# A change to a kernel

A Trainium2 kernel in raw Bass. Each change is traced through the code before it is run; then its result is given, and at the end why.

## The inputs

From the reference program:

~~~python
D_MODEL = 1024
BATCH = 1
SEQ = 512
DEPTH = 2
DEC_BATCH = 1
DEC_SEQ = 32
PAST_LEN = 512
CHUNK = 64
Q_BLOCK = 128
N_EVEN = (DEPTH + 1) // 2
N_ODD = DEPTH // 2
A_WIDTH = D_MODEL // 2
A_QK_DIM = 64
A_V_DIM = 2 * A_QK_DIM
A_HEADS = A_WIDTH // A_V_DIM
B_WIDTH = D_MODEL // 2
B_DK = 128
B_HEADS = B_WIDTH // B_DK
B_DV = B_WIDTH // B_HEADS
C_WIDTH = D_MODEL
C_DK = 128
C_DV = 128
C_HEADS = C_WIDTH // C_DK
CONV_W = 4
D_FF = 2816
EVEN_PROJ = 3 * A_WIDTH + 4 * B_WIDTH
ODD_PROJ = 4 * C_WIDTH + 2 * C_HEADS
NORM_EPS = 1e-6
DIFF_NORM_EPS = 1e-5
kernel_name = 'hybrid_streaming_encoder_step'
~~~

The reference program's inputs, by name, type and shape:

~~~text
x_prompt: float32 [1, 512, 1024]
x_sample: float32 [1, 32, 1024]
cache_attn_k: float32 [1, 1, 512, 4, 2, 64]
cache_attn_v: float32 [1, 1, 512, 4, 128]
state_hgrn: float32 [1, 1, 4, 128, 128]
state_delta: float32 [1, 1, 8, 128, 128]
cache_conv: float32 [1, 1, 3, 3072]
ffn1_norm: float32 [2, 1024]
ffn1_w_in: float32 [2, 1024, 5632]
ffn1_w_out: float32 [2, 2816, 1024]
mix_norm: float32 [2, 1024]
ffn2_norm: float32 [2, 1024]
ffn2_w_in: float32 [2, 1024, 5632]
ffn2_w_out: float32 [2, 2816, 1024]
even_w_in: float32 [1, 1024, 3584]
diff_lambda: float32 [1, 4, 64]
diff_norm: float32 [1, 128]
hgrn_lb_logits: float32 [2, 512]
hgrn_norm: float32 [1, 128]
even_w_out: float32 [1, 1024, 1024]
odd_w_in: float32 [1, 1024, 4112]
conv_w: float32 [1, 4, 3072]
delta_A_log: float32 [1, 8]
delta_dt_bias: float32 [1, 8]
delta_norm: float32 [1, 128]
odd_w_out: float32 [1, 1024, 1024]
final_norm: float32 [1024]
~~~

## The kernel

This version passes the check below. Parts that the changes do not touch are left out, as marked.

~~~python
import math
from contextlib import ExitStack
import numpy as np
import concourse.bass as bass
from concourse import mybir
F32 = mybir.dt.float32
F32R = mybir.dt.float32r
I32 = mybir.dt.int32
ACT = mybir.ActivationFunctionType
ALU = mybir.AluOpType
AX_X = mybir.AxisListType.X
ds = bass.ds
P = 128
D = 1024
KT = D // P
SEQ = 512
DEC = 32
T = SEQ + DEC
TH = T // 2
PAST = 512
FF = 2816
FT = FF // P
UW = 256
FJ = FF // UW
PLAIN_PARTS = ((0, 8),)
OUT_PARTS = ((0, 8), (8, 16), (16, 22))
HEADS = 4
BLK = 128
NB = SEQ // BLK
LEVELS = 7
DEC_LEVELS = 5
CONV = 4
PADT = (CONV - 1) + SEQ + (CONV - 1) + DEC
NEG = -1.0e30
# ... lines 35 to 39 left out
        self.sem = ctx.enter_context(nc.semaphore(name))
        self.credit = credit
    def at(self, count):
        value = count + self.credit
        return max(value, 0) if isinstance(value, int) else value
# ... lines 45 to 48 left out
        self.sem, self.credit = sem, credit
def level_masks():
# ... lines 51 to 53 left out
    for l in range(LEVELS):
        half = 1 << l
        out[:, l, :] = (s // (2 * half) == t // (2 * half)) & ((s // half) % 2 == 0) & ((t // half) % 2 == 1)
    return out
def constants():
# ... lines 59 to 63 left out
    ks = np.arange(PAST + DEC)[None, :]
# ... lines 65 to 74 left out
    return {
        "c_hmask": hmask.reshape(P, LEVELS * HEADS * 64),
        "c_ident": np.eye(P, dtype=np.float32),
        "c_levels": np.concatenate([masks[:, 0:1], masks[:, 1:2].transpose(2, 1, 0), masks[:, 2:]], 1).reshape(P, LEVELS * P),
        "c_alibi": alibi.astype(np.float32),
# ... lines 80 to 85 stand in the diff
    def __init__(self, nc, start, end):
        self.nc, self.at, self.end = nc, start, end
    def buf(self, name, shape, dt=F32):
        size = 4 * int(np.prod(shape[1:]))
        where = self.at
        self.at += (size + 31) // 32 * 32
        assert self.at <= self.end, f"{name}: {self.at - self.end} bytes too many"
        return self.nc.alloc_sbuf_tensor_at(name, shape, dt, offset=where)
def program(nc, io, stop_after=None):
    with ExitStack() as ctx:
        build(nc, ctx, io)
def build(nc, ctx, io):
    def sb(name, shape, dt=F32):
        return ctx.enter_context(nc.sbuf_tensor(name, shape, dt))
    passed = {eng.engine: ctx.enter_context(nc.semaphore(f"passed_{name}"))
              for name, eng in (("act", nc.scalar), ("pool", nc.gpsimd), ("dve", nc.vector), ("pe", nc.tensor))}
    def set_apart(eng):
        eng.sem_inc(passed[eng.engine], 1)
    def sig(name, credit=0):
        return Sig(ctx, nc, name, credit)
    def again(first, count):
# ... lines 107 to 114 stand in the diff
    ones = sb("ones", [P, P])
    COLS = 7 * KT + 7 * 24 + 8 + 3
    cols = sb("cols", [P, COLS])
    eps = sb("eps", [P, 2])
# ... lines 119 to 121 left out
    ps = ctx.enter_context(nc.psum_tensor("ps", [P, 8, 512], F32))
# ... lines 123 to 127 left out
    def rows_split(dve, row, done):
# ... lines 129 to 131 left out
        nc.vector.tensor_tensor(row_parts[32:32 + r, :], row, row_parts[0:r, :].bitcast(F32), ALU.subtract).then_inc(done.sem, 1)
    def halves(slot):
        return ps[:, 2 * slot:2 * slot + 2, 0:TH]
    def two(ap):
# ... lines 136 to 141 stand in the diff
    xh = base.buf("xh", [P, KT, T], F32R)
    xl = base.buf("xl", [P, KT, T], F32R)
    norm_end = base.at
    arena = Overlay(nc, base.at, top)
# ... lines 146 to 160 left out
    mixh = mixer.buf("mixh", [P, KT, T], F32R)
# ... lines 162 to 170 left out
    kn = av.buf("kn", [P, NB, P])
# ... lines 172 to 202 left out
    db = dv.buf("db", [P, 24, T])
# ... lines 204 to 209 left out
    gcol = dv.buf("gcol", [P, NB + 1, 8])
    ngamc = dv.buf("ngamc", [P, NB + 1, 8])
# ... lines 212 to 214 left out
    pre = [dv_in.buf(f"pre{s}", [P, PADT]) for s in range(2)]
# ... lines 216 to 220 left out
    dlev = dm.buf("dlev", [P, LEVELS, P])
    gate_at = Overlay(nc, arena.at, top)
    dgate = gate_at.buf("dgate", [P, KT, T])
# ... lines 224 to 233 left out
    dw_ = Overlay(nc, norm_at.at, norm_end)
    both = lambda where, name: [where.buf(f"{name}{g}", [P, HEADS, BLK]) for g in range(2)]
# ... lines 236 to 245 left out
    sdec = both(dv_blk, "sdec")
    sprompt = both(dv_blk, "sprompt")
    dr, dvv = dX, dZ
# ... lines 249 to 254 stand in the diff
    final = Overlay(nc, arena.at, top)
    yout = [final.buf(f"yout{s}", [P, D]) for s in range(5)]
    final_n = Overlay(nc, norm_at.at, norm_end)
    yt = final_n.buf("yt", [P, KT, T])
    ycol = final_n.buf("ycol", [P, 8])
    raw_loaded = [sig(f"raw_loaded{s}") for s in range(2)]
    hi_done = sig("hi_done", 2)
    lo_done = sig("lo_done", 2)
    unit_done = sig("unit_done", 2)
# ... lines 264 to 272 left out
    x_ready = sig("x_ready")
# ... lines 274 to 288 left out
    res_psum = sig("res_psum")
# ... lines 290 to 367 left out
    dl_state_in = sig("dl_state_in")
# ... lines 369 to 379 left out
    dl_qk = sig("dl_qk")
# ... lines 381 to 391 left out
    dl_r = sig("dl_r")
    dl_vp = sig("dl_vp")
    dl_v = sig("dl_v")
    dl_o = again(hg_o, NB + 1)
    dl_oc = again(hg_oc, NB + 1)
# ... lines 397 to 402 left out
    dl_og = again(hg_og, NB + 1)
    dl_hi = again(hg_hi, NB + 1)
    dl_lo = again(hg_lo, NB + 1)
# ... lines 406 to 411 stand in the diff
    y_scaled = sig("y_scaled")
# ... lines 413 to 416 left out
    FFN_UNITS = 2 * FJ + 12
    U_FFN = [0, FFN_UNITS + 18, 2 * FFN_UNITS + 18, 3 * FFN_UNITS + 38]
    U_EVEN = FFN_UNITS
    U_ODD = 3 * FFN_UNITS + 18
# ... lines 421 to 434 left out
    def mm3(pe_out, slot, k, c, rh, rl, rk, first, last):
        w_hi = wh[slot][:, k, c * P:(c + 1) * P]
        w_lo = wl[slot][:, k, c * P:(c + 1) * P]
# ... lines 438 to 482 left out
    def ffn_in_pe(pe, f, n):
        u0 = U_FFN[f]
        def pair(j):
            for s in range(2):
                u = u0 + 2 * j + s
                pe.wait_ge(lo_done.sem, lo_done.at(u + 1))
                for c in range(2):
                    if s == 0:
                        pe.wait_ge(gate_scaled.sem, gate_scaled.at(2 * FJ * f + 2 * j + c - 1))
                    else:
                        if c == 1:
                            pe.wait_ge(rms_ready.sem, rms_ready.at(n + 1))
                        pe.wait_ge(h_made.sem, h_made.at(2 * FJ * f + 2 * j + c - 1))
                    if isinstance(j, int):
                        slot_free(pe, n, 2 * s + c)
                    for k in range(KT):
                        if s == 0 and c == 0:
                            pe.wait_ge(xl_ready.sem, xl_ready.at(8 * n + k + 1))
                        last = mm3(2 * s + c, s, k, c, xh, xl, k, k == 0, k == KT - 1)
                        if k == KT - 1 and c == 0:
                            last.then_inc((gate_psum if s == 0 else up_psum).sem, 1)
                    if isinstance(j, int) and s == 0 and c == 0:
                        stats_pe(pe, n)
                last.then_inc(unit_done.sem, 1)
# ... lines 507 to 509 left out
    def ffn_in_act(act, f, n):
        u0, g0 = U_FFN[f], 2 * FJ * f
        def pair(j):
            split_hi(act, u0 + 2 * j + 1, 1)
            if isinstance(j, int):
                stats_act(act, n)
            for c in range(2):
                act.wait_ge(gate_scaled.sem, gate_scaled.at(g0 + 2 * j + c + 1))
                set_apart(act)
                nc.scalar.activation(gbuf[c][:], gbuf[c][:], ACT.Silu).then_inc(gate_silu.sem, 1)
            split_hi(act, u0 + 2 * j + 2, 0)
            for c in range(2):
                act.wait_ge(h_made.sem, h_made.at(g0 + 2 * j + c + 1))
                set_apart(act)
                nc.scalar.activation(tile(hh, 2 * j + c), sq[c][:], ACT.Copy).then_inc(hh_ready.sem, 1)
# ... lines 525 to 535 left out
    def ffn_in_dve(dve, f, n):
        u0, g0 = U_FFN[f], 2 * FJ * f
        def pair(j):
            split_lo(dve, u0 + 2 * j + 1, 1)
            if isinstance(j, int):
                stats_dve(dve, n)
                dve.wait_ge(rstd_ready.sem, rstd_ready.at(n + 1))
            for c in range(2):
                if c == 0:
                    dve.wait_ge(gate_psum.sem, gate_psum.at(FJ * f + j + 1))
                else:
                    dve.wait_ge(unit_done.sem, unit_done.at(u0 + 2 * j + 1))
                nc.vector.tensor_tensor(two(gbuf[c][:]), halves(c), two(rstd[:]), ALU.mult).then_inc(gate_scaled.sem, 1)
            split_lo(dve, u0 + 2 * j + 2, 0)
            for c in range(2):
                dve.wait_ge(gate_rstd.sem, gate_rstd.at(g0 + 2 * j + c + 1))
                if c == 0:
                    dve.wait_ge(up_psum.sem, up_psum.at(FJ * f + j + 1))
                else:
                    dve.wait_ge(unit_done.sem, unit_done.at(u0 + 2 * j + 2))
                nc.vector.tensor_tensor(two(sq[c][:]), halves(2 + c), two(gbuf[c][:]), ALU.mult).then_inc(h_made.sem, 1)
            for c in range(2):
                dve.wait_ge(hh_ready.sem, hh_ready.at(g0 + 2 * j + c + 1))
                nc.vector.tensor_tensor(tile(hl, 2 * j + c), sq[c][:], tile(hh, 2 * j + c).bitcast(F32),
                                        ALU.subtract).then_inc(hl_ready.sem, 1)
# ... lines 561 to 568 stand in the diff
                    u = u0 + 2 * len(parts) * jj + step
                    slot = step % 2
                    pe.wait_ge(lo_done.sem, lo_done.at(u + 1))
# ... lines 572 to 581 left out
                    for c in range(2):
                        if i == 0:
                            pe.wait_ge(x_ready.sem, x_ready.at(8 * n + 4 * jj + 2 * q + c - 3))
                        for k in range(early, k1):
                            if jj == 0 and q == 0 and c == 0:
                                src_ready(pe, k)
                            last = mm3(2 * q + c, slot, k - k0, c, rh, rl, k, k == 0, k == parts[-1][1] - 1)
# ... lines 589 to 617 stand in the diff
                if c == 0:
                    dve.wait_ge(res_psum.sem, res_psum.at(4 * o + 2 * jj + q + 1))
                else:
                    dve.wait_ge(unit_done.sem, unit_done.at(u0 + len(parts) * (2 * jj + q + 1)))
                nc.vector.scalar_tensor_tensor(out=two(tile(x, m)), in0=halves(2 * q + c), scalar=scale,
                                               in1=two(tile(x, m)), op0=ALU.mult, op1=ALU.add).then_inc(x_ready.sem, 1)
            if final:
                for c in range(2):
                    m = 4 * jj + 2 * q + c
                    dve.wait_ge(x_ready.sem, x_ready.at(8 * n + m + 1))
                    nc.vector.tensor_scalar(yt[:, m, :], x[:, m, :], gain(6, m), None, ALU.mult).then_inc(y_scaled.sem, 1)
# ... lines 629 to 638 stand in the diff
                    pair(jj, q, False)
    def hidden_ready(f):
        return lambda pe, k: pe.wait_ge(hl_ready.sem, hl_ready.at(2 * FJ * f + k + 1))
    def stream(sp, u, slot, dst, src):
        sp.wait_ge(lo_done.sem, lo_done.at(u - 1))
        sp.dma_start(dst, src).then_inc(raw_loaded[slot].sem, 16)
    def stream_ffn(sp, f, w_in, w_out):
        u0 = U_FFN[f]
# ... lines 647 to 651 left out
        with sp.Fori(0, 2) as jj:
            for q in range(2):
                for i, (k0, k1) in enumerate(OUT_PARTS):
                    step = 3 * q + i
                    stream(sp, u0 + 2 * FJ + 6 * jj + step, step % 2, raw[step % 2][:, 0:k1 - k0, :],
                           wo[:, k0:k1, ds(UW * (2 * jj + q), UW)])
    def stream_plain(sp, u0, w, n_pairs, col=lambda j: 2 * UW * j):
# ... lines 659 to 820 left out
        ks, vs = att[:, 4 + h, :], att[:, 8 + h, :]
# ... lines 822 to 1087 left out
        def bank(self, i, m, rows=None):
            return ps[0:rows or self.n, i, 0:HEADS * m].rearrange("p (h t) -> p h t", h=HEADS)
# ... lines 1090 to 1185 left out
        def state(k, hg, old, new, bank):
            if old is not None:
                dve.wait_ge(hg_tot.sem, hg_tot.at(hg.lev(hg.levels - 1)))
                dve.wait_ge(hg_state.sem, hg_state.at(k - 1))
                if hg.a == SAMPLE:
                    dve.wait_ge(hg_o.sem, hg_o.at(hg.turn))
                nc.vector.tensor_tensor(new[:], old[:], hg.total(hg.levels).broadcast_to([P, HEADS, P]), ALU.mult).then_inc(hg_half.sem, 1)
                dve.wait_ge(hg_half.sem, hg_half.at(k - 1))
                dve.wait_ge(hg_up.sem, hg_up.at(k))
                nc.vector.tensor_tensor(new[:], new[:], hg.bank(bank, P, P), ALU.add).then_inc(hg_state.sem, 1)
            else:
                dve.wait_ge(hg_up.sem, hg_up.at(k))
                nc.vector.tensor_copy(new[:], hg.bank(bank, P, P)).then_inc(hg_state.sem, 1)
# ... lines 1199 to 1321 left out
    GB = NB + 1
# ... lines 1323 to 1588 left out
    class DBlock:
# ... lines 1590 to 1594 left out
        def e(self, g):
            return 2 * self.b + g + 1
# ... lines 1597 to 1609 left out
        def rows(self, kind, g):
# ... lines 1611 to 1616 left out
    GROUPS = range(2)
    def bank(g, i, n, rows=P):
        return ps[0:rows, 4 * g + i, 0:HEADS * n].rearrange("p (h t) -> p h t", h=HEADS)
    ODD_GAIN = cols[:, G3 + 2:G3 + 3]
    def onorm_root(act, dp):
        act.wait_ge(dl_oss.sem, dl_oss.at(dp.e(1)))
        nc.scalar.activation(ort[0:dp.n, dp.b, :], oss[0:dp.n, dp.b, :], ACT.Sqrt, scale=1.0 / P,
                             bias=eps[0:dp.n, 0:1]).then_inc(dl_ort.sem, 1)
# ... lines 1625 to 1640 left out
    def onorm_lo(dve, dp, g):
        dve.wait_ge(dl_hi.sem, dl_hi.at(dp.e(g)))
        nc.vector.scalar_tensor_tensor(out=dp.heads(dlo, g), in0=gst[g][:, :, 0:dp.n], scalar=ODD_GAIN,
                                       in1=dp.heads(mixh, g).bitcast(F32), op0=ALU.mult, op1=ALU.subtract).then_inc(dl_lo.sem, 1)
    def onorm_turn(pe, dp, g):
        pe.wait_ge(dl_on.sem, dl_on.at(dp.e(g)))
# ... lines 1647 to 1652 stand in the diff
            act.wait_ge(dl_gam.sem, dl_gam.at(dl.e(g)))
            act.wait_ge(dl_s.sem, dl_s.at(dl.before(g)))
            act.wait_ge(dl_kq.sem, dl_kq.at(dl.before(g)))
            act.wait_ge(dl_w1.sem, dl_w1.at(dl.e(g)))
            nc.scalar.activation(egam[g][:, :, 0:n], bank(g, 2, n), ACT.Exp).then_inc(dl_eg.sem, 1)
# ... lines 1658 to 1660 left out
        for g in GROUPS:
            act.wait_ge(dl_vt.sem, dl_vt.at(dl.e(g)))
            nc.scalar.activation(dvn[g][0:n], bank(g, 3, P, n), ACT.Copy).then_inc(dl_vn.sem, 1)
        for g in GROUPS:
            act.wait_ge(dl_kt.sem, dl_kt.at(dl.e(g)))
            act.wait_ge(dl_w2.sem, dl_w2.at(dl.e(g)))
# ... lines 1667 to 1675 stand in the diff
                    act.wait_ge(dl_ut.sem, dl_ut.at(dl.lez(l - 1, g)))
                    nc.scalar.activation(dU[g][0:n, :, 0:n], bank(g, 2, n, n), ACT.Copy).then_inc(dl_uc.sem, 1)
                if 1 < l < dl.levels:
                    act.wait_ge(dl_z.sem, dl_z.at(dl.lev(l, g)))
# ... lines 1680 to 1690 stand in the diff
        for g in GROUPS:
            act.wait_ge(dl_o.sem, dl_o.at(dl.e(g)))
            nc.scalar.activation(dl.rows(2, g), bank(g, 1, P, n), ACT.Copy).then_inc(dl_oc.sem, 1)
        for g in GROUPS:
            act.wait_ge(dl_oc.sem, dl_oc.at(dl.e(g)))
            act.wait_ge(dl_ks.sem, dl_ks.at(dl.e(g)))
            nc.scalar.activation(dl.rows(1, g), dl.rows(2, g), ACT.Square).then_inc(dl_osq.sem, 1)
    def delta_pool(pool, dl):
# ... lines 1699 to 1711 left out
        eye = ident[0:n, 0:n].unsqueeze(1).broadcast_to([n, HEADS, n])
# ... lines 1713 to 1728 left out
    def delta_dve(dve, dl, dp):
# ... lines 1730 to 1735 left out
        eye = ident[0:n, 0:n].unsqueeze(1).broadcast_to([n, HEADS, n])
# ... lines 1737 to 1746 left out
        def first_x(g):
            dve.wait_ge(dl_z.sem, dl_z.at(dl.lev(0, g)))
            nc.vector.tensor_tensor(dX[g][0:n, :, 0:n], eye, bank(g, 0, n, n), ALU.subtract).then_inc(dl_xu.sem, 1)
        strict(0)
        level0(0)
        strict(1)
# ... lines 1753 to 1764 stand in the diff
                nc.vector.tensor_tensor(dX[g][0:n, :, 0:n], dX[g][0:n, :, 0:n], bank(g, 0, n, n), ALU.subtract).then_inc(dl_xu.sem, 1)
            if l == 1:
# ... lines 1767 to 1769 left out
                for g in GROUPS:
                    nc.vector.tensor_tensor(dW[g][0:n, :, 0:n], bank(g, 1, n, n), dW[g][0:n, :, 0:n], ALU.mult).then_inc(dl_qk.sem, 1)
            if dp and l == scale:
                onorm_scale(dve, dp)
            for g in GROUPS:
                if dp and l == gates[g]:
# ... lines 1776 to 1781 stand in the diff
            dve.wait_ge(dl_ut.sem, dl_ut.at(dl.lez(dl.levels - 1, g)))
            nc.vector.tensor_tensor(dr[g][0:n], dvn[g][0:n], bank(g, 3, P, n), ALU.subtract).then_inc(dl_r.sem, 1)
# ... lines 1784 to 1790 left out
    def delta_pe(pe, dl, dp):
# ... lines 1792 to 1828 left out
        for l in range(1, dl.levels):
            for g in GROUPS:
# ... lines 1831 to 1835 left out
                pe.wait_ge(dl_xu.sem, dl_xu.at(dl.lev(l - 1, g)))
# ... lines 1837 to 1843 stand in the diff
            if l == dl.levels - 2:
                for g in GROUPS:
                    if dp:
                        pe.wait_ge(dl_og.sem, dl_og.at(dp.e(g)))
# ... lines 1848 to 1852 left out
            for g in GROUPS:
# ... lines 1854 to 1858 left out
                    pe.wait_ge(dl_uc.sem, dl_uc.at(dl.lez(l - 1, g)))
# ... lines 1860 to 1865 stand in the diff
            pe.wait_ge(dl_r.sem, dl_r.at(dl.e(g)))
# ... lines 1867 to 1869 left out
            ins.then_inc(dl_vp.sem, 1)
# ... lines 1871 to 1876 stand in the diff
            ins.then_inc(dl_o.sem, 1)
# ... lines 1878 to 1880 left out
    def odd_act(act, n):
# ... lines 1882 to 1885 left out
        act.wait_ge(unit_done.sem, unit_done.at(U_ODD + 16))
# ... lines 1887 to 1902 stand in the diff
        act.wait_ge(dl_stored.sem, dl_stored.at(64))
    def odd_dve(dve, n):
# ... lines 1905 to 1907 left out
        for g in GROUPS:
# ... lines 1909 to 1917 stand in the diff
        for g in GROUPS:
            onorm_gate(dve, last, g)
        for g in GROUPS:
            onorm_lo(dve, last, g)
    def odd_pool(pool):
        for i in range(16):
# ... lines 1924 to 1926 left out
            nc.gpsimd.tensor_tensor(l2x[i % 2][:], db[:, i, :], db[:, i, :], ALU.mult).then_inc(l2_full.sem, 1)
            pool.wait_ge(l2_sq.sem, l2_sq.at(i + 1))
            pool.wait_ge(l2_full.sem, l2_full.at(i + 1))
            pool.wait_ge(l2_psum.sem, l2_psum.at(max(0, i // 2 - 1)))
# ... lines 1931 to 1938 stand in the diff
        pe.wait_ge(l2_done.sem, l2_done.at(16))
# ... lines 1940 to 1953 stand in the diff
        for m in range(KT):
            nc.tensor.transpose(ps[:, 6, 7 * m:7 * m + 7], rows_gain[:, m * P:(m + 1) * P], ident[0:7, 0:7])
# ... lines 1956 to 2002 left out
    def output_pe(pe, n):
        def rows(b, r):
# ... lines 2005 to 2028 left out
    def output_act(act, n):
# ... lines 2030 to 2034 left out
        for i, (b, r) in enumerate(YB[0::2]):
            act.wait_ge(y_psum.sem, y_psum.at(b + 1))
            nc.scalar.activation(yout[b][0:r, :].rearrange("p (a n) -> p a n", a=2), y_banks(b, r), ACT.Copy,
                                 scale=ycol[0:r, b:b + 1]).then_inc(y_act.sem, 1)
# ... lines 2039 to 2065 left out
    def _(act):
# ... lines 2067 to 2091 left out
        out_act(act, U_EVEN + 14, PLAIN_PARTS, 2, False)
        ffn_in_act(act, 1, 2)
        out_act(act, U_FFN[1] + 2 * FJ, OUT_PARTS, 3, False)
# ... lines 2095 to 2101 stand in the diff
    @block.gpsimd
    def _(pool):
# ... lines 2104 to 2118 left out
    def _(dve):
# ... lines 2120 to 2129 left out
        out_dve(dve, U_EVEN + 14, 1, PLAIN_PARTS, 2, 1.0, False)
        ffn_in_dve(dve, 1, 2)
        out_dve(dve, U_FFN[1] + 2 * FJ, 2, OUT_PARTS, 3, 0.5, False)
# ... lines 2133 to 2139 stand in the diff
    @block.tensor
    def _(pe):
        for s in (unit_done,):
# ... lines 2143 to 2148 left out
        out_pe(pe, U_EVEN + 14, 1, PLAIN_PARTS, mixh, mixl, 2, lambda e, k: e.wait_ge(att_mixed.sem, att_mixed.at(k + 1)) if k < HEADS else e.wait_ge(hg_lo.sem, hg_lo.at(NB + 1)), hgrn_between)
        ffn_in_pe(pe, 1, 2)
        out_pe(pe, U_FFN[1] + 2 * FJ, 2, OUT_PARTS, hh, hl, 3, hidden_ready(1))
# ... lines 2152 to 2158 stand in the diff
OUTPUTS = (
    ("y_prompt", (1, SEQ, D)), ("y_sample", (1, DEC, D)),
    ("k_prompt", (1, 1, SEQ, HEADS, 2, 64)), ("v_prompt", (1, 1, SEQ, HEADS, P)),
# ... lines 2162 to 2170 left out
    io = {name: nc.dram_tensor(name, a.shape, mybir.dt.from_np(a.dtype), kind="ExternalInput").ap()
          for name, a in arrays.items()}
# ... lines 2173 to 2176 left out
~~~

## The check

Each version is built for the chip and then run in the instruction-level simulator with its race detector on. The run must end, and the outputs must be finite and agree with the reference within bounds. A version can fail by a data race, a semaphore race, a deadlock, NaN or inf, wrong values, a read of memory that it has not written, or a refusal by the build. The simulator fills memory that was never written with NaN and refuses most reads of bytes that still belong to an earlier tile.

## Change 1, to the kernel above

~~~diff
--- before.py
+++ after.py
@@ -80,6 +80,8 @@
         "c_alibi_dec": alibi_dec,
         "c_causal": causal,
         "c_tri": (t >= s).astype(np.float32),
+        "c_tri_s": ((t >= s) & (t // DEC == s // DEC)).astype(np.float32),
+        "c_causal_s": np.where((t >= s) & (t // DEC == s // DEC), 0.0, NEG).astype(np.float32),
         "c_slopes": slopes,
     }
 class Overlay:
@@ -107,8 +109,8 @@
         return Later(first.sem, first.credit + count)
     x = sb("x", [P, KT, T])
     raw = [sb(f"raw{s}", [P, KT, UW]) for s in range(2)]
-    wh = [sb(f"wh{s}", [P, KT, UW], F32R) for s in range(2)]
-    wl = [sb(f"wl{s}", [P, KT, UW], F32R) for s in range(2)]
+    wh = [sb("wh0", [P, KT, UW], F32R)]
+    wl = [sb("wl0", [P, KT, UW], F32R)]
     rstd = sb("rstd", [P, T])
     sq = [sb(f"sq{s}", [P, T]) for s in range(2)]
     ident = sb("ident", [P, P])
@@ -136,6 +138,10 @@
         return ap.rearrange("p (a b) -> p a b", a=2)
     top = nc.sbuf_usable_end
     base = Overlay(nc, (nc.sbuf_base + 31) // 32 * 32, top)
+    sample_at = Overlay(nc, base.at, top)
+    wh.append(base.buf("wh1", [P, KT, UW], F32R))
+    wl.append(base.buf("wl1", [P, KT, UW], F32R))
+    sample_at.end = base.at
     row_parts = Overlay(nc, base.at, top).buf("row_parts", [48, T], F32R)
     ssq = base.buf("ssq", [P, T])
     norm_at = Overlay(nc, base.at, top)
@@ -249,6 +255,15 @@
     oss = dw_.buf("oss", [P, NB + 1, 8])
     ort = dw_.buf("ort", [P, NB + 1, 8])
     touch = dw_.buf("touch", [P, 8])
+    tri_s = sample_at.buf("tri_s", [P, P])
+    causal_s = sample_at.buf("causal_s", [P, P])
+    (sW, sBT, sBl, sX, sU, sZ, sEg, sKn, sRt, sR, sV, sO, sSq) = [sample_at.buf(f"s{i}", [P, 2, P]) for i in range(13)]
+    sK = sO
+    sPad = sample_at.buf("sPad", [P, HEADS, P])
+    sgate = dw_.buf("sgate", [P, 2])
+    sngam = dw_.buf("sngam", [P, 2])
+    scoef = dw_.buf("scoef", [P, 2])
+    shead = dw_.buf("shead", [P, HEADS])
     odd_lo = Overlay(nc, mixer.at, top)
     dlo = odd_lo.buf("dlo", [P, KT, T], F32R)
     kcoef = [dw_.buf(f"kcoef{g}", [P, HEADS]) for g in range(2)]
@@ -406,6 +421,12 @@
     dl_up = sig("dl_up")
     dl_s = sig("dl_s")
     dl_stored = sig("dl_stored")
+    sm_tables = sig("sm_tables")
+    sm_psum = sig("sm_psum")
+    sm_act = sig("sm_act")
+    sm_dve = sig("sm_dve")
+    sm_scaled = sig("sm_scaled")
+    sm_packed = sig("sm_packed")
     tail_psum = sig("tail_psum")
     tail_copied = sig("tail_copied")
     tail_stored = sig("tail_stored")
@@ -561,8 +582,8 @@
         pair(0)
         with dve.Fori(1, FJ) as j:
             pair(j)
-    def out_pe(pe, u0, o, parts, rh, rl, n, src_ready, between=None):
-        for jj in range(2):
+    def out_pe(pe, u0, o, parts, rh, rl, n, src_ready, between=None, jj0=0):
+        for jj in range(jj0, 2):
             for q in range(2):
                 for i, (k0, k1) in enumerate(parts):
                     step = q * len(parts) + i
@@ -589,29 +610,29 @@
                         if c == 0 and i == len(parts) - 1:
                             last.then_inc(res_psum.sem, 1)
                     last.then_inc(unit_done.sem, 1)
-    def out_act(act, u0, parts, n, end):
+    def out_act(act, u0, parts, n, end, split_made=False):
         final = end
         def pair(jj, q, end):
             for i in range(len(parts)):
                 step = q * len(parts) + i
-                if not (end and q == 1 and i == len(parts) - 1):
+                if not (end and q == 1 and i == len(parts) - 1) and not (split_made and jj == 0 and q == 0):
                     split_hi(act, u0 + 2 * len(parts) * jj + step + 1, (step + 1) % 2, next_kt(parts, i))
             for c in range(2):
                 feed_act(act, n, 4 * jj + 2 * q + c, c, not final)
-        if end:
+        if end or split_made:
             for jj in range(2):
                 for q in range(2):
-                    pair(jj, q, jj == 1)
+                    pair(jj, q, end and jj == 1)
         else:
             with act.Fori(0, 2) as jj:
                 for q in range(2):
                     pair(jj, q, False)
-    def out_dve(dve, u0, o, parts, n, scale, end):
+    def out_dve(dve, u0, o, parts, n, scale, end, split_made=False):
         final = end
         def pair(jj, q, end):
             for i in range(len(parts)):
                 step = q * len(parts) + i
-                if not (end and q == 1 and i == len(parts) - 1):
+                if not (end and q == 1 and i == len(parts) - 1) and not (split_made and jj == 0 and q == 0):
                     split_lo(dve, u0 + 2 * len(parts) * jj + step + 1, (step + 1) % 2, next_kt(parts, i))
             for c in range(2):
                 m = 4 * jj + 2 * q + c
@@ -629,10 +650,10 @@
             else:
                 for c in range(2):
                     feed_dve(dve, n, 4 * jj + 2 * q + c)
-        if end:
+        if end or split_made:
             for jj in range(2):
                 for q in range(2):
-                    pair(jj, q, jj == 1)
+                    pair(jj, q, end and jj == 1)
         else:
             with dve.Fori(0, 2) as jj:
                 for q in range(2):
@@ -1647,6 +1668,238 @@
         for h in range(HEADS):
             ins = nc.tensor.transpose(bank(g, 3, dp.n)[:, h, :], dp.rows(2, g)[:, h, :], ident[0:dp.n, 0:dp.n])
         ins.then_inc(dl_ot.sem, 1)
+    SM_PSUM = {name: i + 1 for i, name in enumerate(
+        ("gam", "kk", "b0", "z1", "x1", "z2", "x2", "z3", "x3", "z4", "x4", "ks", "rt", "v", "o", "up0", "up1", "ss"))}
+    SM_ACT = {name: i + 1 for i, name in enumerate(
+        ("eg", "w", "kc", "kn", "u2", "z2", "u3", "z3", "u4", "z4", "u5", "r", "v", "oc", "sq", "ssc", "root", "hi"))}
+    SM_DVE = {name: i + 1 for i, name in enumerate(
+        ("pack", "pre", "bt", "qk", "b0", "u0", "x0", "z1", "x1", "bl2", "x2", "bl3", "x3", "bl4", "x4", "rt",
+         "pad0", "st0", "pad1", "st1", "inv", "on", "og", "lo"))}
+    SAMPLE_STEPS = (
+        {"2a": "gam", "2b": "kk", "3a": "b0", "3b": "z1", "4a": "x1", "4b": "z2", "5a": "x2", "5b": "z3", "6a": "x3", "6b": "z4"},
+        {"2a": "x4", "2b": "ks", "3b": "rt", "4a": "v", "4b": "o", "5b": "ss"},
+        {"1b": "root", "3b": "on", "4b": "hi", "5b": "lo"},
+        {})
+    def sample_step(b, l, half):
+        return SAMPLE_STEPS[b].get(f"{l}{half}")
+    def after_psum(eng, name):
+        eng.wait_ge(sm_psum.sem, sm_psum.at(SM_PSUM[name]))
+    def after_act(eng, name):
+        eng.wait_ge(sm_act.sem, sm_act.at(SM_ACT[name]))
+    def after_dve(eng, name):
+        eng.wait_ge(sm_dve.sem, sm_dve.at(SM_DVE[name]))
+    def sbank(i, part):
+        return ps[:, 1 + 4 * i, 256 * part:256 * part + 256].rearrange("p (g t) -> p g t", g=2)
+    def sample_tokens(kind):
+        return db[:, 8 * kind:8 * kind + 8, SEQ:T]
+    def by_head(buf):
+        return buf[:].rearrange("p g (h t) -> p (g h) t", h=HEADS)
+    def sample_pe(pe, step):
+        k_of = lambda g: sample_tokens(1)[:, HEADS * g:HEADS * g + HEADS, :]
+        q_of = lambda g: sample_tokens(0)[:, HEADS * g:HEADS * g + HEADS, :]
+        def turn_x():
+            for g in GROUPS:
+                nc.tensor.transpose(sbank(0, 0)[:, g, :], sX[:, g, :], ident[:])
+        if step == "gam":
+            pe.wait_ge(sm_tables.sem, sm_tables.at(32))
+            pe.wait_ge(dl_qk.sem, dl_qk.at(1))
+            after_dve(pe, "pack")
+            for g in GROUPS:
+                ins = nc.tensor.matmul(sbank(0, 0)[:, g, :], sgate[:, g:g + 1].broadcast_to([P, P]), tri_s[:], start=True, stop=True)
+            ins.then_inc(sm_psum.sem, 1)
+        if step == "kk":
+            pe.wait_ge(dl_qk.sem, dl_qk.at(2))
+            for g in GROUPS:
+                nc.tensor.matmul(sbank(1, 0)[:, g, :], sK[:, g, :], sK[:, g, :], start=True, stop=True)
+                ins = nc.tensor.matmul(sbank(1, 1)[:, g, :], sK[:, g, :], q_of(g), start=True, stop=True)
+            ins.then_inc(sm_psum.sem, 1)
+        if step == "b0":
+            after_dve(pe, "b0")
+            after_act(pe, "eg")
+            for g in GROUPS:
+                nc.tensor.transpose(sbank(0, 0)[:, g, :], sBl[:, g, :], ident[:])
+            for g in GROUPS:
+                ins = nc.tensor.transpose(sbank(1, 1)[:, g, :], sK[:, g, :], ident[:])
+            ins.then_inc(sm_psum.sem, 1)
+        if step in ("z1", "z2", "z3", "z4"):
+            l = int(step[1])
+            after_dve(pe, f"x{l - 1}")
+            if l == 1:
+                after_act(pe, "kn")
+            else:
+                after_dve(pe, f"bl{l}")
+                turn_x()
+            for g in GROUPS:
+                ins = nc.tensor.matmul(sbank(1, 0)[:, g, :], (sBT if l == 1 else sBl)[:, g, :], sX[:, g, :], start=True, stop=True)
+            ins.then_inc(sm_psum.sem, 1)
+        if step in ("x1", "x2", "x3", "x4"):
+            if step == "x1":
+                after_dve(pe, "z1")
+            else:
+                after_act(pe, "z" + step[1])
+            for g in GROUPS:
+                ins = nc.tensor.matmul(sbank(1, 0)[:, g, :], sU[:, g, :], sZ[:, g, :], start=True, stop=True)
+            ins.then_inc(sm_psum.sem, 1)
+        if step == "ks":
+            after_dve(pe, "x4")
+            pe.wait_ge(dl_state_in.sem, dl_state_in.at(32))
+            pe.wait_ge(sm_scaled.sem, sm_scaled.at(1))
+            turn_x()
+            for g in GROUPS:
+                for h in range(HEADS):
+                    ins = nc.tensor.matmul(sbank(1, 0)[:, g, DEC * h:DEC * h + DEC], sdec[g][:, h, :], k_of(g)[:, h, :], start=True, stop=True)
+            ins.then_inc(sm_psum.sem, 1)
+        if step == "rt":
+            after_dve(pe, "rt")
+            for g in GROUPS:
+                ins = nc.tensor.transpose(sbank(1, 0)[:, g, :], sRt[:, g, :], ident[:])
+            ins.then_inc(sm_psum.sem, 1)
+        if step == "v":
+            after_act(pe, "r")
+            for g in GROUPS:
+                ins = nc.tensor.matmul(sbank(0, 0)[:, g, :], sU[:, g, :], sR[:, g, :], start=True, stop=True)
+            ins.then_inc(sm_psum.sem, 1)
+        if step == "o":
+            after_act(pe, "v")
+            for g in GROUPS:
+                nc.tensor.matmul(sbank(1, 0)[:, g, :], sV[:, g, :], sW[:, g, :], start=True, stop=False)
+                for h in range(HEADS):
+                    ins = nc.tensor.matmul(sbank(1, 0)[:, g, DEC * h:DEC * h + DEC], sdec[g][:, h, :], q_of(g)[:, h, :],
+                                           start=False, stop=h == HEADS - 1)
+            ins.then_inc(sm_psum.sem, 1)
+            after_dve(pe, "pad0")
+            nc.tensor.matmul(bank(0, 1, P), sKn[:, 0, :], sPad[:], start=True, stop=True).then_inc(sm_psum.sem, 1)
+        if step == "ss":
+            after_dve(pe, "pad1")
+            nc.tensor.matmul(bank(0, 1, P), sKn[:, 1, :], sPad[:], start=True, stop=True).then_inc(sm_psum.sem, 1)
+            after_act(pe, "sq")
+            nc.tensor.matmul(sbank(1, 1), ones[:], sSq[:], start=True, stop=True).then_inc(sm_psum.sem, 1)
+    def sample_act(act, step):
+        if step == "gam":
+            after_dve(act, "pre")
+            nc.scalar.activation(sEg[:], sbank(0, 0), ACT.Exp).then_inc(sm_act.sem, 1)
+            for g in GROUPS:
+                ins = nc.scalar.activation(sW[:, g, :], sW[:, g, :], ACT.Exp, bias=sngam[:, g:g + 1])
+            ins.then_inc(sm_act.sem, 1)
+            nc.scalar.activation(scoef[:], scoef[:], ACT.Exp).then_inc(sm_act.sem, 1)
+        if step == "b0":
+            after_psum(act, "b0")
+            after_act(act, "kc")
+            for g in GROUPS:
+                ins = nc.scalar.activation(sKn[:, g, :], sbank(1, 1)[:, g, :], ACT.Copy, scale=scoef[:, g:g + 1])
+            ins.then_inc(sm_act.sem, 1)
+        if step in ("z2", "z3", "z4"):
+            after_psum(act, step)
+            nc.scalar.activation(sU[:], sbank(0, 0), ACT.Copy).then_inc(sm_act.sem, 1)
+            nc.scalar.activation(sZ[:], sbank(1, 0), ACT.Copy).then_inc(sm_act.sem, 1)
+        if step == "ks":
+            after_psum(act, "ks")
+            nc.scalar.activation(sU[:], sbank(0, 0), ACT.Copy).then_inc(sm_act.sem, 1)
+        if step == "rt":
+            after_psum(act, "rt")
+            nc.scalar.activation(sR[:], sbank(1, 0), ACT.Copy).then_inc(sm_act.sem, 1)
+        if step == "v":
+            after_psum(act, "v")
+            nc.scalar.activation(sV[:], sbank(0, 0), ACT.Copy).then_inc(sm_act.sem, 1)
+        if step == "o":
+            after_psum(act, "o")
+            nc.scalar.activation(sO[:], sbank(1, 0), ACT.Copy).then_inc(sm_act.sem, 1)
+            nc.scalar.activation(sSq[:], sbank(1, 0), ACT.Square).then_inc(sm_act.sem, 1)
+        if step == "ss":
+            after_psum(act, "ss")
+            nc.scalar.activation(sSq[:], sbank(1, 1), ACT.Copy).then_inc(sm_act.sem, 1)
+        if step == "root":
+            after_act(act, "ssc")
+            nc.scalar.activation(sSq[:], sSq[:], ACT.Sqrt, scale=1.0 / P, bias=eps[:, 0:1]).then_inc(sm_act.sem, 1)
+        if step == "hi":
+            after_dve(act, "og")
+            nc.scalar.activation(mixh[:, :, SEQ:T], by_head(sO), ACT.Copy, scale=ODD_GAIN).then_inc(sm_act.sem, 1)
+    def sample_pack(dve):
+        dve.wait_ge(unit_done.sem, unit_done.at(U_ODD + 16))
+        dve.wait_ge(sm_tables.sem, sm_tables.at(32))
+        nc.vector.memset(shead[:], 0.0).then_inc(sm_packed.sem, 1)
+        dve.wait_ge(sm_packed.sem, sm_packed.at(1))
+        nc.vector.tensor_copy(by_head(sK), sample_tokens(1))
+        for h in range(HEADS):
+            rows = slice(DEC * h, DEC * h + DEC)
+            nc.vector.memset(shead[rows, h:h + 1], 1.0)
+            nc.vector.tensor_copy(sgate[rows, :], gcol[0:DEC, NB, h:8:HEADS])
+            ins = nc.vector.tensor_copy(sngam[rows, :], ngamc[0:DEC, NB, h:8:HEADS])
+        ins.then_inc(sm_dve.sem, 1)
+    def sample_dve(dve, step):
+        def level_mask(l):
+            return dlev[:, l:l + 1, :].broadcast_to([P, 2, P])
+        def pad(g):
+            nc.vector.tensor_tensor(sPad[:], sV[:, g, :].unsqueeze(1).broadcast_to([P, HEADS, P]),
+                                    shead[:].unsqueeze(2).broadcast_to([P, HEADS, P]), ALU.mult).then_inc(sm_dve.sem, 1)
+        def state(g):
+            for h in range(HEADS):
+                ins = nc.vector.scalar_tensor_tensor(out=sdec[g][:, h, :], in0=sdec[g][:, h, :],
+                                                     scalar=sEg[:, g, DEC * h + DEC - 1:DEC * h + DEC],
+                                                     in1=bank(0, 1, P)[:, h, :], op0=ALU.mult, op1=ALU.add)
+            ins.then_inc(sm_dve.sem, 1)
+        eye = ident[:].unsqueeze(1).broadcast_to([P, 2, P])
+        if step == "gam":
+            after_psum(dve, "gam")
+            nc.vector.tensor_tensor(sW[:], sbank(0, 0), causal_s[:].unsqueeze(1).broadcast_to([P, 2, P]), ALU.add)
+            for h in range(HEADS):
+                rows = slice(DEC * h, DEC * h + DEC)
+                ins = nc.vector.tensor_tensor(scoef[rows, :], sbank(0, 0)[rows, :, DEC * h + DEC - 1], sngam[rows, :], ALU.add)
+            ins.then_inc(sm_dve.sem, 1)
+        if step == "kk":
+            after_psum(dve, "kk")
+            after_act(dve, "w")
+            nc.vector.tensor_tensor(sBT[:], sbank(1, 0), sW[:], ALU.mult).then_inc(sm_dve.sem, 1)
+            nc.vector.tensor_tensor(sW[:], sbank(1, 1), sW[:], ALU.mult).then_inc(sm_dve.sem, 1)
+            after_dve(dve, "bt")
+            nc.vector.tensor_tensor(sBl[:], sBT[:], level_mask(0), ALU.mult).then_inc(sm_dve.sem, 1)
+            after_dve(dve, "b0")
+            nc.vector.tensor_tensor(sU[:], eye, sBl[:], ALU.subtract).then_inc(sm_dve.sem, 1)
+        if step == "b0":
+            after_psum(dve, "b0")
+            nc.vector.tensor_tensor(sX[:], eye, sbank(0, 0), ALU.subtract).then_inc(sm_dve.sem, 1)
+        if step == "z1":
+            after_psum(dve, "z1")
+            nc.vector.tensor_tensor(sZ[:], sbank(1, 0), level_mask(1), ALU.mult).then_inc(sm_dve.sem, 1)
+        if step in ("x1", "x2", "x3", "x4"):
+            l = int(step[1])
+            after_psum(dve, step)
+            nc.vector.tensor_tensor(sX[:], sX[:], sbank(1, 0), ALU.subtract).then_inc(sm_dve.sem, 1)
+            if l < 4:
+                after_psum(dve, "b0" if l == 1 else f"z{l}")
+                nc.vector.tensor_tensor(sBl[:], sBT[:], level_mask(l + 1), ALU.mult).then_inc(sm_dve.sem, 1)
+        if step == "ks":
+            after_psum(dve, "ks")
+            nc.vector.tensor_tensor(by_head(sRt), sample_tokens(2), sbank(1, 0).rearrange("p g (h t) -> p (g h) t", h=HEADS),
+                                    ALU.subtract).then_inc(sm_dve.sem, 1)
+        if step == "v":
+            after_act(dve, "v")
+            pad(0)
+        if step == "o":
+            after_psum(dve, "up0")
+            dve.wait_ge(dl_state_in.sem, dl_state_in.at(32))
+            state(0)
+            pad(1)
+        if step == "ss":
+            after_psum(dve, "up1")
+            state(1)
+        if step == "on":
+            after_act(dve, "root")
+            nc.vector.reciprocal(sSq[:], sSq[:]).then_inc(sm_dve.sem, 1)
+            after_dve(dve, "inv")
+            nc.vector.tensor_tensor(sO[:], sO[:], sSq[:], ALU.mult).then_inc(sm_dve.sem, 1)
+            after_dve(dve, "on")
+            nc.vector.tensor_tensor(by_head(sO), by_head(sO), dgate[:, :, SEQ:T], ALU.mult).then_inc(sm_dve.sem, 1)
+        if step == "lo":
+            after_act(dve, "hi")
+            nc.vector.scalar_tensor_tensor(out=dlo[:, :, SEQ:T], in0=by_head(sO), scalar=ODD_GAIN, in1=mixh[:, :, SEQ:T].bitcast(F32),
+                                           op0=ALU.mult, op1=ALU.subtract).then_inc(sm_dve.sem, 1)
+    def sample_scale(pool):
+        after_act(pool, "eg")
+        after_psum(pool, "b0")
+        for kind in range(2):
+            ins = nc.gpsimd.tensor_tensor(sample_tokens(kind), sample_tokens(kind), by_head(sEg), ALU.mult)
+        ins.then_inc(sm_scaled.sem, 1)
     def delta_act(act, dl, dp):
         n = dl.n
         for g in GROUPS:
@@ -1667,9 +1920,7 @@
             for h in range(HEADS):
                 ins = nc.scalar.activation(dkn[g][0:n, h, :], bank(g, 3, P, n)[:, h, :], ACT.Copy, scale=kcoef[g][0:n, h:h + 1])
             ins.then_inc(dl_nat.sem, 1)
-        root, back, hi = (0, 1, 3) if dl.dec else (1, 2, 5)
-        if dp and root == 0:
-            onorm_root(act, dp)
+        root, back, hi = 1, 2, 5
         for l in range(1, dl.levels + 1):
             for g in GROUPS:
                 if l > 1:
@@ -1680,11 +1931,13 @@
                     nc.scalar.activation(dZ[g][0:n, :, 0:n], bank(g, 0, n, n), ACT.Copy).then_inc(dl_zc.sem, 1)
             if dp and l == root:
                 onorm_root(act, dp)
-            if dp and l == back and not dl.dec:
+            if dp and l == back:
                 nc.scalar.activation(touch[:, 0:1], eps[:, 0:1], ACT.Exp)
             if dp and l == hi:
                 for g in GROUPS:
                     onorm_hi(act, dp, g)
+            for half in "ab":
+                sample_act(act, sample_step(dl.b, l, half))
         for g in GROUPS:
             act.wait_ge(dl_vp.sem, dl_vp.at(dl.e(g)))
             nc.scalar.activation(dvv[g][0:n], bank(g, 0, P, n), ACT.Copy).then_inc(dl_v.sem, 1)
@@ -1753,12 +2006,13 @@
         first_x(0)
         level0(1)
         first_x(1)
-        scale, gates, los = (1, (2, 2), (3, 4)) if dl.dec else (2, (3, 4), (5, 6))
+        scale, gates, los = 2, (3, 4), (5, 6)
         for g in GROUPS:
             dve.wait_ge(dl_z.sem, dl_z.at(dl.lev(1, g)))
             nc.vector.tensor_tensor(dZ[g][0:n, :, 0:n], bank(g, 0, n, n),
                                     dlev[0:n, 1:2, 0:n].broadcast_to([n, HEADS, n]), ALU.mult).then_inc(dl_zm.sem, 1)
         for l in range(1, dl.levels):
+            sample_dve(dve, sample_step(dl.b, l, "a"))
             for g in GROUPS:
                 dve.wait_ge(dl_xz.sem, dl_xz.at(dl.lez(l, g)))
                 dve.wait_ge(dl_xu.sem, dl_xu.at(dl.lev(l - 1, g)))
@@ -1776,6 +2030,9 @@
                     onorm_gate(dve, dp, g)
                 if dp and l == los[g]:
                     onorm_lo(dve, dp, g)
+            if dl.b == 0 and l == 1:
+                sample_pack(dve)
+            sample_dve(dve, sample_step(dl.b, l, "b"))
         for g in GROUPS:
             dve.wait_ge(dl_ks.sem, dl_ks.at(dl.e(g)))
             dve.wait_ge(dl_vn.sem, dl_vn.at(dl.e(g)))
@@ -1837,7 +2094,8 @@
                 for h in range(HEADS):
                     ins = nc.tensor.matmul(bank(g, 0, n, n)[:, h, :], strict[0:n, h, 0:n], dX[g][0:n, h, 0:n], start=True, stop=True)
                 ins.then_inc(dl_z.sem, 1)
-            if dp and l == (2 if dl.dec else 3):
+            sample_pe(pe, sample_step(dl.b, l, "a"))
+            if dp and l == 3:
                 for g in GROUPS:
                     pe.wait_ge(dl_nat.sem, dl_nat.at(dl.e(g)))
                     onorm_turn(pe, dp, g)
@@ -1860,6 +2118,7 @@
                 for h in range(HEADS):
                     ins = nc.tensor.matmul(bank(g, 0, n, n)[:, h, :], dU[g][0:n, h, 0:n], dZ[g][0:n, h, 0:n], start=True, stop=True)
                 ins.then_inc(dl_xz.sem, 1)
+            sample_pe(pe, sample_step(dl.b, l, "b"))
         for g in GROUPS:
             transpose_x(dl.levels - 1, g)
         for g in GROUPS:
@@ -1871,6 +2130,9 @@
         for g in GROUPS:
             pe.wait_ge(dl_v.sem, dl_v.at(dl.e(g)))
             pe.wait_ge(dl_qk.sem, dl_qk.at(dl.e(g)))
+            if dl.b < 2:
+                after_act(pe, ("z4", "ssc")[dl.b])
+                after_dve(pe, ("bl4", "st1")[dl.b])
             for h in range(HEADS):
                 nc.tensor.matmul(bank(g, 1, P, n)[:, h, :], dl.tokens(0, g)[:, h, :], dl.state[g][:, h, :], start=True, stop=False)
                 ins = nc.tensor.matmul(bank(g, 1, P, n)[:, h, :], dW[g][0:n, h, 0:n], dvv[g][0:n, h, :], start=False, stop=True)
@@ -1887,16 +2149,18 @@
         sd = io["state_delta"][0, 0].rearrange("h d e -> d h e")
         for g in range(2):
             act.dma_start(sdec[g][:], sd[:, 4 * g:4 * g + 4, :]).then_inc(dl_state_in.sem, 16)
+        act.dma_start(tri_s[:], io["c_tri_s"]).then_inc(sm_tables.sem, 16)
+        act.dma_start(causal_s[:], io["c_causal_s"]).then_inc(sm_tables.sem, 16)
         for b in range(NB):
             delta_act(act, DBlock(b), DBlock(b - 1) if b else None)
+            if b == 2:
+                after_dve(act, "st1")
+                for g in GROUPS:
+                    act.dma_start(io["delta_sample"][0, 0].rearrange("h d e -> d h e")[:, 4 * g:4 * g + 4, :], sdec[g][:]).then_inc(dl_stored.sem, 16)
         act.wait_ge(dl_s.sem, dl_s.at(2 * NB))
         for g in GROUPS:
             act.dma_start(io["delta_prompt"][0, 0].rearrange("h d e -> d h e")[:, 4 * g:4 * g + 4, :], sprompt[g][:]).then_inc(dl_stored.sem, 16)
-        delta_act(act, DBlock(NB), DBlock(NB - 1))
-        act.wait_ge(dl_s.sem, dl_s.at(2 * GB))
-        for g in GROUPS:
-            act.dma_start(io["delta_sample"][0, 0].rearrange("h d e -> d h e")[:, 4 * g:4 * g + 4, :], sdec[g][:]).then_inc(dl_stored.sem, 16)
-        last = DBlock(NB)
+        last = DBlock(NB - 1)
         onorm_root(act, last)
         for g in GROUPS:
             onorm_hi(act, last, g)
@@ -1909,9 +2173,7 @@
             nc.vector.memset(sprompt[g][:], 0.0)
         for b in range(NB):
             delta_dve(dve, DBlock(b), DBlock(b - 1) if b else None)
-        dve.wait_ge(dl_state_in.sem, dl_state_in.at(32))
-        delta_dve(dve, DBlock(NB), DBlock(NB - 1))
-        last = DBlock(NB)
+        last = DBlock(NB - 1)
         for g in GROUPS:
             onorm_sum(dve, last, g)
         onorm_scale(dve, last)
@@ -1931,8 +2193,16 @@
             nc.gpsimd.tensor_tensor(l2l[i % 4][:], l2x[i % 2][:], l2q[i % 4][:].bitcast(F32), ALU.subtract).then_inc(l2_lo.sem, 1)
         pool.wait_ge(l2_done.sem, l2_done.at(16))
         pool.wait_ge(dl_tables.sem, dl_tables.at(32))
-        for b in range(GB):
+        for b in range(NB):
             delta_pool(pool, DBlock(b))
+            if b == 0:
+                sample_scale(pool)
+        u = U_ODD + 17
+        after_dve(pool, "lo")
+        pool.wait_ge(raw_loaded[1].sem, raw_loaded[1].at(8 * (u - 1) + 16))
+        nc.gpsimd.tensor_copy(wh[1][:], raw[1][:]).then_inc(hi_done.sem, 1)
+        pool.wait_ge(hi_done.sem, hi_done.at(u + 1))
+        nc.gpsimd.tensor_tensor(wl[1][:], raw[1][:], wh[1][:].bitcast(F32), ALU.subtract).then_inc(lo_done.sem, 1)
     def odd_pe(pe, n):
         odd_proj_pe(pe, n)
         pe.wait_ge(proj_out.sem, proj_out.at(I_ODD + 32))
@@ -1940,14 +2210,35 @@
         pe.wait_ge(dl_tables.sem, dl_tables.at(32))
         for b in range(NB):
             delta_pe(pe, DBlock(b), DBlock(b - 1) if b else None)
-        pe.wait_ge(dl_state_in.sem, dl_state_in.at(32))
-        delta_pe(pe, DBlock(NB), DBlock(NB - 1))
-        last = DBlock(NB)
-        for g in GROUPS:
-            pe.wait_ge(dl_r.sem, dl_r.at(last.e(g)))
-            onorm_turn(pe, last, g)
-        pe.wait_ge(dl_s.sem, dl_s.at(2 * GB))
-        pe.wait_ge(dl_og.sem, dl_og.at(2 * GB))
+    def odd_out_first(pe):
+        last, u0, n = DBlock(NB - 1), U_ODD + 16, 5
+        def tile_half(q, c, b):
+            for k in range(KT):
+                w_hi, w_lo = wh[q][:, k, c * P:(c + 1) * P], wl[q][:, k, c * P:(c + 1) * P]
+                for a, (w, r) in enumerate(((w_hi, mixh), (w_hi, dlo), (w_lo, mixh))):
+                    ins = nc.tensor.matmul(ps[:, 2 * (2 * q + c) + b, 0:TH], w, r[:, k, b * TH:(b + 1) * TH],
+                                           start=k == 0 and a == 0, stop=k == KT - 1 and a == 2)
+            return ins
+        pe.wait_ge(dl_lo.sem, dl_lo.at(2 * (NB - 1)))
+        for q in range(2):
+            pe.wait_ge(lo_done.sem, lo_done.at(u0 + q + 1))
+            pe.wait_ge(dl_v.sem, dl_v.at(last.e(q)))
+            pe.wait_ge(dl_s.sem, dl_s.at(last.e(q)))
+            for c in range(2):
+                pe.wait_ge(x_ready.sem, x_ready.at(8 * n + 2 * q + c - 3))
+                tile_half(q, c, 0)
+            if q == 0:
+                for g in GROUPS:
+                    pe.wait_ge(dl_r.sem, dl_r.at(last.e(g)))
+                    onorm_turn(pe, last, g)
+        for q in range(2):
+            pe.wait_ge(dl_oc.sem, dl_oc.at(last.e(q)))
+            pe.wait_ge(dl_og.sem, dl_og.at(last.e(q)))
+            pe.wait_ge(dl_lo.sem, dl_lo.at(2 * NB))
+            after_dve(pe, "lo")
+            for c in range(2):
+                ins = tile_half(q, c, 1)
+                ins.then_inc((res_psum if c == 0 else unit_done).sem, 1)
     def load_pe(pe):
         pe.wait_ge(vec_loaded.sem, vec_loaded.at(16 * VECS))
         pe.wait_ge(consts_set.sem, consts_set.at(1))
@@ -2095,7 +2386,7 @@
         ffn_in_act(act, 2, 3)
         out_act(act, U_FFN[2] + 2 * FJ, OUT_PARTS, 4, False)
         odd_act(act, 4)
-        out_act(act, U_ODD + 16, PLAIN_PARTS, 5, False)
+        out_act(act, U_ODD + 16, PLAIN_PARTS, 5, False, True)
         ffn_in_act(act, 3, 5)
         out_act(act, U_FFN[3] + 2 * FJ, OUT_PARTS, 6, True)
         output_act(act, 6)
@@ -2133,7 +2424,7 @@
         ffn_in_dve(dve, 2, 3)
         out_dve(dve, U_FFN[2] + 2 * FJ, 3, OUT_PARTS, 4, 0.5, False)
         odd_dve(dve, 4)
-        out_dve(dve, U_ODD + 16, 4, PLAIN_PARTS, 5, 1.0, False)
+        out_dve(dve, U_ODD + 16, 4, PLAIN_PARTS, 5, 1.0, False, True)
         ffn_in_dve(dve, 3, 5)
         out_dve(dve, U_FFN[3] + 2 * FJ, 5, OUT_PARTS, 6, 0.5, True)
         output_dve(dve, 6)
@@ -2152,7 +2443,8 @@
         ffn_in_pe(pe, 2, 3)
         out_pe(pe, U_FFN[2] + 2 * FJ, 3, OUT_PARTS, hh, hl, 4, hidden_ready(2))
         odd_pe(pe, 4)
-        out_pe(pe, U_ODD + 16, 4, PLAIN_PARTS, mixh, dlo, 5, lambda e, k: e.wait_ge(dl_lo.sem, dl_lo.at(2 * NB + 1 + k // 4)))
+        odd_out_first(pe)
+        out_pe(pe, U_ODD + 16, 4, PLAIN_PARTS, mixh, dlo, 5, None, jj0=1)
         ffn_in_pe(pe, 3, 5)
         out_pe(pe, U_FFN[3] + 2 * FJ, 5, OUT_PARTS, hh, hl, 6, hidden_ready(3))
         output_pe(pe, 6)
~~~

### Trace

1. Hunks in order.
 - Tables c_tri_s and c_causal_s are added.
 - wh1/wl1 move into `base`, and `sample_at` overlays them with tri_s, causal_s, thirteen s-buffers and sPad. Small ones go to dw_.
 - Six sm_ semaphores are added.
 - out_pe gets jj0; out_act and out_dve get split_made.
 - sample_pe/act/dve/pack/scale are added, on PSUM banks 1 and 5 through `sbank`.
 - The delta functions call them at half steps, and the decode branches go.
 - delta_pe waits on ("z4","ssc") and ("bl4","st1") before o.
 - odd_act, odd_dve, odd_pool and odd_pe drop block NB, and pool splits unit U_ODD+17.
 - odd_out_first computes the first output units by token halves.

2. Does the overlay fit? wh1 and wl1 take 8·256·4 = 8192 bytes each, 16384 together. tri_s 512 + causal_s 512 + 13·1024 = 13312 + sPad 2048 = 16384. It fits exactly, and every size is a multiple of 32. Total SBUF does not grow by this, because wh1/wl1 only moved.

3. Are the bytes of wh1 free when the tables land? odd_act runs `act.wait_ge(unit_done.sem, unit_done.at(U_ODD + 16))` before the two dma_starts, so unit U_ODD+15 in slot 1 has been consumed. sample_pack waits for the same count and for sm_tables 32.

4. Unit numbering. FFN_UNITS = 34, U_ODD = 120, u = 137, slot 1. The 69th odd unit needs 69·16 = 1104, and `8 * (u - 1) + 16` = 1104. out_act/out_dve skip jj=0,q=0, which is unit 137 exactly, so each unit is split once. Unit 136's unit_done comes after PE's wait for lo_done.at(138), so a later split of slot 0 is behind pool's increments if it waits for that unit. The body of split_hi is left out.

5. Pool overwrites wh1 after `after_dve(pool, "lo")`, count 24. The last sample accesses are act "hi" reading sO, and lo itself. PE's last reads (up1, ss) come before root. Those bytes are finished.

6. Increment order. ACT: eg, w, kc at 2a; kn at 3a; u2,z2 at 4b; u3,z3 at 5b; u4,z4 at 6b; block 1: u5, r, v, oc, sq, ssc; block 2: root, hi. That is 18, as in SM_ACT. DVE: pack, pre, bt, qk, b0, u0, x0, z1, x1, bl2, x2, bl3, x3, bl4, x4, rt, pad0, st0, pad1, st1, inv, on, og, lo: 24. PE: o and up0 in "o", up1 and ss in "ss": 18. The names agree with the counts.

7. Who writes sK, sgate and shead first? sample_pack does, the head rows of sgate in four 32-row pieces, and PE's gam waits for "pack". The copies from rows 0:32 to 32h have one input, so no two-input quadrant mismatch arises. sU comes from u0 before x1, sZ from z1, sKn from kn. No unwritten read is visible.

8. PSUM banks 1 and 5 in block 0. delta_dve at l == 1 reads `bank(g, 1, n, n)` (ps banks 1 and 5, all 512 columns) and increments dl_qk. The sample path first writes bank 1 at 2a after `dl_qk.at(1)`, and bank 5 at 2b after `dl_qk.at(2)`. Both guards are explicit.

9. End of block 0. z4 at 6b writes banks 1 and 5; ACT copies both; PE's o waits for `after_act(pe, "z4")` and "bl4". That handover closes.

10. Block 1, step 2a, is "x4". PE writes `sbank(1, 0)`, which is ps[:, 5, 0:256]. Its guard is the else branch: `after_act(pe, "z" + step[1])`, z4, already reached in block 0. In block 1 bank 5 again holds group 1's query-key product, whose reader is DVE's `tensor_tensor(dW[g]..., bank(g, 1, n, n), dW[g]..., ALU.mult).then_inc(dl_qk.sem, 1)`. Group 1 gives dl_qk 4. Does PE wait for 4?

11. Printed PE waits before 2a of block 1: `dl_xu.at(dl.lev(l - 1, g))` at l = 2 gives the X update of level 1. DVE issues both of those updates before `if l == 1:` and its two dl_qk multiplies. So dl_xu for both groups says nothing about dl_qk 4. PE may pass, run its z matmuls for l = 2 and then write bank 5 while DVE reads it or has not yet read it. The level-2 x matmuls and their waits come later.

12. Could another engine carry the order? z4 on ACT dates from block 0. The pool level products feed from earlier data as far as printed; lines 1831 to 1835 are left out. Block 0 at the same place needed an explicit dl_qk wait, which suggests the common code carries none. The consumer of dl_qk is PE's o at the block's end, where `dl_qk.at(dl.e(g))` is waited for. The next sample step, "ks", waits for DVE's "x4", queued behind dl_qk 4, so ks is covered; x4 is not.

13. Consequence. The Trainium skill's PSUM page says that TensorE writing and VectorE reading one bank × quadrant at once is an error, to be guarded by bank with a semaphore. The bytes overlap too: columns 0:256 are heads 0 and 1 of group 1, so a late read would also give a wrong dW.

14. Remaining banks. up0 overwrites bank 1 after "v" was copied and "pad0"; state(0) reads it before pad1, which gates up1. ss writes columns 256:512 of bank 5 after "sq". PE's o of block 1 waits for ssc and st1. These are closed.

15. odd_out_first: the first halves cover tokens 0:272, blocks 0 to 2, and wait for dl_lo 6; banks 0, 2, 4, 6 follow dl_v and dl_s. Odd banks wait for dl_oc and dl_og, which cover reads of banks 1, 3, 5 and 7. `dl_stored.at(64)` equals four DMAs of 16. No cycle shows: pool waits for lo, and PE's second halves wait for pool.

16. Weighing. The one open access is x4 in block 1 writing PSUM bank 5 with no wait on dl_qk 4. The detector works on ordering, so it would be met before any wrong value. The left-out lines 1831 to 1835 are the remaining doubt. The forecast is a data race on PSUM between PE and DVE.

Verdict before the run: it fails with a data race (chance of passing: 27 in 100).

### Result

The version failed with a data race.

~~~text
PsumBankConflict: PSUM bank conflict (core 0): PE WRITE(ps) and the earlier DVE READ(ps) both use PSUM bank 5, partitions 0-31, and nothing orders them: the earlier instruction is DVE instruction #1140 and engine PE is only synchronized with DVE instructions through #1136.
Prior Instruction I-6260 : DVE TensorTensor out=[dt.float32@dW1_165_set:[[512, 128], [1, 512]]] in=[dt.float32@ps_set+2560:[[4096, 128], [1, 512]], dt.float32@dW1_165_set:[[512, 128], [1, 512]]] op=AluOpType.mult  update:S[dl_qk]++1
Current Instruction I-16320 :  PE Matmult wait:S[sm_act]>=10 out=[dt.float32@ps_set+2560:[[4096, 128], [1, 128]]] in=[dt.float32@s5_196_set:[[256, 128], [1, 128]], dt.float32@s4_195_set:[[256, 128], [1, 128]]] start_tensor_calc=True stop_tensor_calc=True tile_size=(128, 128) tile_position=(0, 0) 
~~~

## Trying a fix

Steps 10 to 12 found this fault. The PE write that waits for `S[sm_act]>=10`, which is "z4", is the block 1 "x4" matmul on bank 5. DVE #1140 is the group 1 `dl_qk` multiply, and PE is ordered only through #1136. The repair must make x4 wait for `dl_qk` 4.

~~~diff
--- before.py
+++ after.py
@@ -1738,4 +1738,6 @@
             else:
                 after_act(pe, "z" + step[1])
+                if step == "x4":
+                    pe.wait_ge(dl_qk.sem, dl_qk.at(4))
             for g in GROUPS:
                 ins = nc.tensor.matmul(sbank(1, 0)[:, g, :], sU[:, g, :], sZ[:, g, :], start=True, stop=True)
~~~

Block 1, group 1 brings `dl_qk` to 4, so the wait puts both query-key reads before the bank 5 write. Later sample steps follow DVE's "x4" and inherit the order. Block 0 already waits for `dl_qk` at the same place, and DVE makes these multiplies before its own step 2a, so a deadlock is unlikely. The main risk is another race, hidden until now, in the later blocks or in `odd_out_first`, where some waits are left out. Chance of passing: 77 in 100.

The patched version passed the check.

The run confirms the cause and the patch: the race is gone and nothing that it hid showed. No chip run was made. The wait cures the fault on the reader's own count. The forecast ties left-out waits to `odd_out_first`, but the diff prints that function whole; its doubt about left-out waits fits the later blocks. In the printed lines no further place shows the slip.

## Why change 1 failed

The Trainium skill's PSUM page gives the deciding rule: TensorE writing while VectorE reads one bank × quadrant is a hardware error, and the reader mostly gets wrong data. On a chip the kernel can raise that error and give wrong values when the two overlap (not run). Before the change PE had no sample writes between the query-key product and its reader, and, in the printed lines, the block's own `dl_qk.at(dl.e(g))` stood before its next write to that bank.

The trace in hindsight. The forecast was right and for the real cause; steps 10 and 11 decided it. Step 15 is loose about pool: PE's direct wait, `lo_done.at(u0 + q + 1)` with q = 1, stands before the first halves of that q, and the second halves only follow it in program order. There is still no cycle, because the sample "lo" that pool waits for does not need them. Recounted: U_ODD = 120, u = 137, overlay 512 + 512 + 13312 + 2048 = 16384 bytes. Steps 11 and 12 rested on left-out lines; the message settles that these do not order PE after the group 1 multiply, since PE is synchronized with DVE only through #1136. Step 4 left split_hi open; the patched version adds only the x4 wait, so the check accepts the rest of the change with it.

To carry over. When a side chain of work borrows PSUM banks from a blocked loop, check in each block that its first write to a bank is ordered after the block's last earlier read of that bank, by a wait of its own or through other waits; a count already reached in the block before does not give that order.
